# A change to a kernel

A Trainium2 kernel in Tile. Each change is traced through the code before it is run; then its result is given, and at the end why.

## The inputs

From the reference program:

~~~python
D_MODEL = 2048
BATCH = 1
SEQ = 256
DEPTH = 2
N_MIXERS = 2
N_SSM_LAYERS = (DEPTH + 1) // 2
N_ATTN_LAYERS = DEPTH // 2
SSM_EXPAND = 2
D_INNER = SSM_EXPAND * D_MODEL
SSM_HEAD_DIM = 64
SSM_HEADS = D_INNER // SSM_HEAD_DIM
SSM_GROUPS = 8
SSM_STATE = 128
CONV_WIDTH = 4
CHUNK = 128
CONV_DIM = D_INNER + 2 * SSM_GROUPS * SSM_STATE
IN_PROJ_DIM = D_INNER + CONV_DIM + SSM_HEADS
ATTN_GROUPS = ((128, 1), (512, 4), (2048, 16))
N_ATTN_GROUPS = len(ATTN_GROUPS)
HEADS_PER_GROUP = 16
ATTN_HEAD_DIM = 64
ATTN_WIDTH = HEADS_PER_GROUP * ATTN_HEAD_DIM
QKV_DIM = 3 * N_ATTN_GROUPS * ATTN_WIDTH
D_FF = 4 * D_MODEL
EPS = 1e-5
kernel_name = "hybrid_ssd_dilated_alibi_trunk"
_drawn_inputs = setup_inputs
def setup_inputs(seed: int = 0) -> dict:
    key = jax.random.key(seed)
    ks = jax.random.split(key, 20)
    f32 = jnp.float32
    nS, nA, L = N_SSM_LAYERS, N_ATTN_LAYERS, DEPTH
    def normal(k, shape, scale):
        return jax.random.normal(k, shape, f32) * scale
    x = jax.random.normal(ks[0], (BATCH, SEQ, D_MODEL), f32)
    norm_mix = 1.0 + normal(ks[1], (L, D_MODEL), 0.02)
    norm_mlp = 1.0 + normal(ks[2], (L, D_MODEL), 0.02)
    ssm_w_in = normal(ks[3], (nS, D_MODEL, IN_PROJ_DIM), D_MODEL ** -0.5)
    ssm_conv_w = normal(ks[4], (nS, CONV_WIDTH, CONV_DIM), CONV_WIDTH ** -0.5)
    ssm_conv_b = normal(ks[5], (nS, CONV_DIM), 0.02)
    dt0 = jnp.exp(jax.random.uniform(ks[6], (nS, SSM_HEADS), f32,
                                     math.log(1e-3), math.log(1e-1)))
    ssm_dt_bias = dt0 + jnp.log(-jnp.expm1(-dt0))
    ssm_a_log = jnp.log(jax.random.uniform(ks[7], (nS, SSM_HEADS), f32, 1.0, 16.0))
    ssm_d = 1.0 + normal(ks[8], (nS, SSM_HEADS), 0.02)
    ssm_norm_w = 1.0 + normal(ks[9], (nS, D_INNER), 0.02)
    ssm_w_out = normal(ks[10], (nS, D_INNER, D_MODEL), D_INNER ** -0.5)
    attn_w_qkv = normal(ks[11], (nA, D_MODEL, QKV_DIM), D_MODEL ** -0.5)
    attn_w_o = normal(ks[12], (nA, ATTN_WIDTH, D_MODEL), ATTN_WIDTH ** -0.5)
    mlp_w1 = normal(ks[13], (L, D_MODEL, D_FF), D_MODEL ** -0.5)
    mlp_w2 = normal(ks[14], (L, D_FF, D_MODEL), D_FF ** -0.5)
    final_norm = 1.0 + normal(ks[15], (D_MODEL,), 0.02)
    return {"x": x, "norm_mix": norm_mix, "norm_mlp": norm_mlp,
            "ssm_w_in": ssm_w_in, "ssm_conv_w": ssm_conv_w, "ssm_conv_b": ssm_conv_b,
            "ssm_dt_bias": ssm_dt_bias, "ssm_a_log": ssm_a_log, "ssm_d": ssm_d,
            "ssm_norm_w": ssm_norm_w, "ssm_w_out": ssm_w_out,
            "attn_w_qkv": attn_w_qkv, "attn_w_o": attn_w_o,
            "mlp_w1": mlp_w1, "mlp_w2": mlp_w2, "final_norm": final_norm}
def setup_inputs(seed=0):
    import zlib
    import numpy as np
    out = dict(_drawn_inputs(seed))
    spreads = {}
    factors = {'norm_mlp': 2.763, 'ssm_d': 5.63, 'ssm_norm_w': 3.545, 'final_norm': 2.749}
    for name, (base, spread) in spreads.items():
        noise = np.random.default_rng([zlib.crc32(name.encode()), seed]).standard_normal(out[name].shape)
        drawn = base * np.exp(spread * noise) if base else spread * noise
        out[name] = __import__('jax').numpy.asarray(drawn.astype(out[name].dtype))
    for name, factor in factors.items():
        out[name] = (out[name] * factor).astype(out[name].dtype)
    return out
~~~

## The kernel

This version passes the check below. Parts that the changes do not touch are left out, as marked.

~~~python
import math
from contextlib import ExitStack
import concourse.bass as bass
import concourse.tile as tile
from concourse import mybir
from concourse._compat import with_exitstack
F32 = mybir.dt.float32
F32R = mybir.dt.float32r
AF = mybir.ActivationFunctionType
ALU = mybir.AluOpType
AX = mybir.AxisListType
P = 128
S = 256
NH = S // P
D = 2048
KT = D // P
EPS = 1e-5
G = 8
HG = 8
HD = 64
NHEAD = G * HG
GW = HG * HD
CW = 4
NVEC = 2 * P + NHEAD + 34 + G * 6 * (CW + 1)
AG = 3
AH = 16
NHP = AH // 2
DILATION = (1, 4, 16)
WINDOW = (128, 512, 2048)
FAR = 3.0e38
DFF = 4 * D
FC = 8
# ... lines 33 to 50 stand in the diff
    plan += [("o", kq, j) for kq in range(2) for j in range(4)]
    plan += mlp_plan(1)
    return plan
CHUNK_ORDER = ("1a U0 1b U1 5a U2 5b 3a U3 3b U4 6a U5 6b 7a U6 7b 2a 4a U7 2b 4b").split()
PRODUCTS = {
# ... lines 56 to 61 stand in the diff
        if c + 1 < FC:
            for item in CHUNK_ORDER:
                if item[0] == "U":
                    plan.append(("w1", layer, c + 1, int(item[1])))
                else:
                    plan.append(("w2", layer, c, item))
        else:
            plan += [("w2", layer, c, j, q) for j in range(4) for q in range(2)]
    return plan
@with_exitstack
def hybrid_trunk_kernel(ctx: ExitStack, tc: tile.TileContext, a: dict, out: bass.AP):
    nc = tc.nc
    const = ctx.enter_context(tc.tile_pool(name="const", bufs=1))
    wts = ctx.enter_context(tc.tile_pool(name="wts", bufs=1))
    work = ctx.enter_context(tc.tile_pool(name="work", bufs=1))
    psum = ctx.enter_context(tc.tile_pool(name="psum", bufs=1, space=bass.MemoryType.PSUM))
    dram = ctx.enter_context(tc.tile_pool(name="dram", bufs=1, space=bass.MemoryType.DRAM))
    class Slots:
        def __init__(self, n):
            self.order, self.user = list(range(n)), {}
        def peek(self, among):
            return next(k for k in self.order if k in among)
        def use(self, k, i=None):
            self.order.remove(k)
            self.order.append(k)
            self.user[k] = i
            return k
    banks_of, raws, splits = Slots(8), Slots(3), Slots(4)
    def bank(name, among):
        k = banks_of.use(banks_of.peek(among))
        return psum.tile([P, 512], F32, tag=f"b{k}", name=name, bufs=1)
    def mm_bank(name):
        return bank(name, range(4))
    def sm_bank(name):
        return bank(name, range(4, 8))
    x_res = const.tile([P, NH, D], F32, name="x_res")
    gains = const.tile([P, 4, KT], F32, name="gains")
    ident = const.tile([P, P], F32, name="ident")
# ... lines 100 to 103 left out
    ssq_junk = const.tile([P, 512], F32, name="ssq_junk")
    nc.vector.memset(ssq_junk, 0.0)
    def warm(n):
        ps = sm_bank("warm")
        for _ in range(n):
            nc.tensor.matmul(ps, ssq_junk[:, :P], ssq_junk, start=True, stop=True)
    warm(2)
    plan = unit_plan()
    ready, load, high, low = {}, {}, {}, {}
    mlp_pool, sums_of, stage = [None], {}, [None]
    cursor = [0, 0]
    latest = [None]
    def source(u):
        kind = u[0]
        if kind == "in":
            return a["w_in"][u[1] * 10 + u[2]], 2048
        if kind == "dt":
# ... lines 121 to 126 stand in the diff
            return a["w_v"][u[1] * 4 + u[2]], 1536
        if kind == "o":
            return a["w_o"][u[1] * 4 + u[2]], 2048
        if kind == "w1":
            return a["w1"][(u[1] * FC + u[2]) * 8 + u[3]], 2048
        if len(u) == 4:
            q, j = PRODUCTS[u[3][0]][1:3]
            j += 2 * (u[3][1] == "b")
        else:
            j, q = u[3:]
        return a["w2"][((u[1] * FC + u[2]) * 4 + j) * 2 + q], 2048
    def begins(u):
        if u[0] in ("w1", "qk", "dt") or u[0] == "in" and u[2] < 6:
            return 16, 32
# ... lines 141 to 165 stand in the diff
        wh = pool.tile([P, 2048 + 16], F32R, tag=f"wh{k}", name=f"wh{i}", bufs=1)[:, at_h:at_h + 2048]
        wl = pool.tile([P, 2048 + 48], F32R, tag=f"wl{k}", name=f"wl{i}", bufs=1)[:, at_l:at_l + 2048]
        ready[i] = (wh, wl)
        for k0, k1 in zip((0, *ends), ends):
# ... lines 170 to 179 stand in the diff
                    a = sums_of["A" + item[1]]
                    nc.vector.tensor_tensor(a[:, c], a[:, c], raw[:, c], ALU.add)
                if how == "sum":
                    high[i] = nc.scalar.activation(wh[:, c], raw[:, c], AF.Copy, scale=-1.0).ins
                    low[i] = nc.vector.scalar_tensor_tensor(
                        wl[:, c], raw[:, c], -1.0, wh[:, c].bitcast(F32),
                        op0=ALU.mult, op1=ALU.subtract).ins
                else:
                    high[i] = nc.scalar.activation(wh[:, c], raw[:, c], AF.Copy).ins
                    low[i] = nc.vector.tensor_tensor(wl[:, c], raw[:, c], wh[:, c].bitcast(F32),
                                                     ALU.subtract).ins
            yield
    def take(*u):
        i = cursor[0]
        assert plan[i] == u, (plan[i], u)
        cursor[0] += 1
        while cursor[1] < len(plan) and splits.user.get(split_slot(cursor[1]), -1) < i:
            for _ in fetch(cursor[1], (8, 16) if cursor[1] < 6 else (16,)):
                pass
            cursor[1] += 1
        return ready.pop(i)
    def cols_units(us, xs, names, cuts=(), first=False, between=None, made=None):
        ws = [take(*u) for u in us]
        banks = made or [mm_bank(name) for name in names]
        ends = (0, *cuts, KT)
        for k0, k1 in zip(ends, ends[1:]):
            for (wh, wl), ps in zip(ws, banks):
                order = [(kt, part) for kt in range(k0, k1) for part in range(2)]
# ... lines 208 to 219 left out
    def cols_many(us, xs, names, cuts=(12,)):
        banks = cols_units(us[:2], xs, names[:2], cuts, first=True)
# ... lines 222 to 224 left out
    def cols_sum(ps, name, tot=None):
        cross = work.tile([P, S], F32, tag="cross", name=name + "x", bufs=2)
# ... lines 227 to 231 left out
    def rows_unit(banks, us, lhs, k0, nk, n, first, last):
        ws = [take(*u) for u in us]
        kn = nk * len(us)
        for m in range(NH):
            t = slice(m * P, (m + 1) * P)
            for i in range(kn):
                wh, wl = ws[i // nk]
                c = slice((i % nk) * n, (i % nk + 1) * n)
                st, sp = first and i == 0, last and i == kn - 1
                hi, lo = lhs(k0 + i, 0, t), lhs(k0 + i, 1, t)
                nc.tensor.matmul(banks[m][:, :n], hi, wh[:, c], start=st, stop=False)
                nc.tensor.matmul(banks[m][:, :n], hi, wl[:, c], start=False, stop=False)
                latest[0] = nc.tensor.matmul(banks[m][:, :n], lo, wh[:, c], start=False, stop=sp).ins
    def add_residual(banks, j):
        for m in range(NH):
            xc = x_res[:, m, j * 512:(j + 1) * 512]
            nc.vector.tensor_tensor(xc, banks[m], xc, ALU.add)
    def root(dst, ssq, n, name):
        t = work.tile([P, NH], F32, tag="root", name=name, bufs=2)
        k = ssq.shape[-1]
        nc.vector.tensor_scalar(t[:, :k], ssq, 1.0 / n, EPS, ALU.mult, ALU.add)
        nc.gpsimd.tensor_tensor(dst, t[:, :k], halfpow[:, :k], ALU.pow)
# ... lines 254 to 263 left out
        ps = sm_bank(name + "b")
# ... lines 265 to 269 left out
    class Normed:
        def __init__(self, i):
            self.i, self.name = i, f"xn{i}"
            self.xs = None
        def begin(self):
            self.ssq = work.tile([P, NH, 4], F32, tag="ssq", name=self.name + "q", bufs=2)
            self.xs = work.tile([P, KT, 2, S], F32R, tag="xs", name=self.name, bufs=1)
# ... lines 277 to 291 left out
        def factors(self, tot=None):
# ... lines 293 to 296 left out
            self.rs = work.tile([P, NH], F32, tag="rs", name=name + "r", bufs=2)
            root(self.rs, tot, D, name + "rt")
            self.rb = along_rows(self.rs, name)
    def step_on(nx, j):
        if nx is not None:
            with tc.high_priority():
                nx.chunk(j)
    def ssm(nx):
        sp = stage[0] = ctx_ssm.enter_context(tc.tile_pool(name="ssm", bufs=1))
        n0 = Normed(0)
        n0.begin()
        xs = n0.xs
        loads = [fetch(0, (1, 4, 8, 12, 16)), fetch(1, (4, 8, 12, 16)), fetch(2, (4, 8, 12, 16))]
        cursor[1] = 3
        at = 0
# ... lines 312 to 322 stand in the diff
                for q in range(q0, q1):
                    split_x(xs, 4 * j + q, t_x[:, q, :], g0)
                next(loads[0])
            next(loads[1])
            next(loads[2])
            at += hi
        nc.sync.dma_start(gains, a["gains"])
        nc.sync.dma_start(ident, a["ident"])
        vecs = sp.tile([P, -(-NVEC // 16) * 16], F32, name="vecs")[:, :NVEC]
        nc.sync.dma_start(vecs, a["ssm_vecs"])
        tri, lastrow = vecs[:, :P], vecs[:, P:2 * P]
        dskip, normw = vecs[:, 2 * P:2 * P + NHEAD], vecs[:, 2 * P + NHEAD:2 * P + NHEAD + 32]
        hcols = vecs[:, 2 * P + NHEAD + 32:2 * P + NHEAD + 34]
        convw = vecs[:, 2 * P + NHEAD + 34:].rearrange("p (c k) -> p c k", k=CW + 1)
        lhs_x = lambda k, part, t: xs[:, k, part, t]
        sums = sp.tile([P, 4 * S], F32, tag="ab", name="xsq", bufs=1)
# ... lines 339 to 351 left out
        sm = {}
        def steps():
            ps = cols_units([("dt",)], xs, ["dt"])[0]
            tot = cols_sum(ps, "dt")
            raw = sp.tile([P, P], F32, tag="dtraw", name="dtraw")
# ... lines 357 to 390 left out
                             start=True, stop=True)
            acs = sp.tile([P, NH, NHEAD], F32, name="acs")
            nc.vector.tensor_copy(acs.rearrange("p m h -> p (m h)"), ps[:, :P])
            pt = sm_bank("acsT")
            nc.tensor.transpose(pt[:, :P], acs.rearrange("p m h -> p (m h)"), ident)
            acsT = e
            nc.scalar.activation(acsT, pt[:, :P], AF.Copy)
            scratch = dram.tile([NH, NHEAD * P], F32, name="acs_rows")
            nc.scalar.dma_start(scratch.rearrange("m (h t) -> (m h) t", h=NHEAD), acsT)
            pl = sm_bank("acslast")
            nc.tensor.matmul(pl[:, :NHEAD], lastrow, acs[:, 0, :], start=True, stop=True)
            dec = sp.tile([P, NHEAD], F32, name="dec")
            nc.vector.tensor_tensor(dec, pl[:, :NHEAD], acs[:, 0, :], ALU.subtract)
            nc.scalar.activation(dec, dec, AF.Exp)
# ... lines 405 to 411 stand in the diff
            if tot is None:
                tot = cols_sum(ps, name)
            up = upad[(g * 6 + u) % len(upad)]
            nc.vector.tensor_tensor(up[:, 3:], tot, n0.rb, ALU.mult)
            cw = convw[:, g * 6 + u, :]
            acc = sp.tile([P, S], F32, tag="acc", name=name + "a", bufs=2)
            nc.scalar.activation(acc, up[:, 3:], AF.Copy, scale=cw[:, 3:4])
            for k in (2, 1, 0):
                nc.vector.scalar_tensor_tensor(acc, up[:, k:k + S], cw[:, k:k + 1], acc,
                                               op0=ALU.mult, op1=ALU.add)
            o = sp.tile([P, S], F32, tag="conv", name=name + "o", bufs=7)
            nc.scalar.activation(o, acc, AF.Silu, bias=cw[:, 4:5])
            return o
        def split(src, n, tag, name):
            t = sp.tile([P, 2, n], F32R, tag=tag, name=name, bufs=2 if n == P else 1)
            nc.scalar.activation(t[:, 0], src, AF.Copy)
            nc.vector.tensor_tensor(t[:, 1], src, t[:, 0].bitcast(F32), ALU.subtract)
            return t
        def cross(ps, lhs, rhs):
# ... lines 431 to 439 stand in the diff
                with tc.high_priority():
                    ps = sm_bank("xn0q")
                    for m in range(NH):
                        nc.tensor.matmul(ps[:, m:m + 1], sums[:, m * P:(m + 1) * P], tri[:, P - 1:],
                                         start=(m == 0), stop=True, skip_group_check=True)
                    n0.factors(ps[:, :NH])
                tots = [cols_sum(made[u], names[u]) for u in range(2)] + 4 * [None]
                with tc.issue_after(latest[0]):
                    made += cols_units(us[4:5], xs, names[4:5])
                ch = [conv_tile(g, u, made[u], tots[u]) for u in range(5)]
                with tc.issue_after(latest[0]):
# ... lines 451 to 593 stand in the diff
        nc.scalar.dma_start(dist, a["dist"])
        xs, rs, rb = xn.xs, xn.rs, xn.rb
        lhs_x = lambda k, part, t: xs[:, k, part, t]
        oT = ap.tile([P, NHP, 2, S], F32R, name="oT")
        def in_order(make):
            with tc.issue_after(latest[0]):
                return make()
        def scores(hp, hl, qa, ka, kl):
            slope = -alibi_slope(0, 2 * hp + hl)
            out = []
            def matmuls(ps, at, g, qb):
                qs, nk = slice(qb * P, (qb + 1) * P), (qb + 1) * P
                for first, k in ((True, ka), (False, kl)):
                    latest[0] = nc.tensor.matmul(ps[:, at:at + nk], qa[g, hl][:, qs], k[g, hl][:, :nk],
                                                 start=first and at == 0, stop=not first,
                                                 skip_group_check=True).ins
# ... lines 610 to 718 left out
        before = None
# ... lines 720 to 736 left out
    def mlp(layer, pool, xn, done):
        xs, rs, rb = xn.xs, xn.rs, xn.rb
        mlp_pool[0] = pool
        left, right = slice(0, P), slice(P, S)
# ... lines 741 to 743 left out
        class Chunk:
            def __init__(self, c):
                name = f"{layer}_{c}"
                self.c = c
                self.a1 = [pool.tile([P, 4, 2, P], F32R, tag="a1", name="a1" + name, bufs=2)]
                self.a2 = pool.tile([P, 4, 2, S], F32R, tag="a2", name="a2" + name, bufs=2)
                self.r = pool.tile([P, 8, S], F32, tag="r", name="r" + name, bufs=1)
# ... lines 751 to 765 left out
            def plain(self, k, part, t):
                if k < 4:
                    return self.a1[t.start // P][:, k, part]
                return self.a2[:, k - 4, part, t]
            def combine(self):
                r, c = self.r, self.c
                a11, a12, a21, a22 = r[:, :4, left], r[:, 4:, left], r[:, :4, right], r[:, 4:, right]
                parts = {}
                def split(k, t):
                    parts[k] = pool.tile([P, 4, 2, P], F32R, tag="s" + k, name=f"sp{layer}_{c}_{k}", bufs=1)
                    nc.scalar.activation(parts[k][:, :, 0], t, AF.Copy)
                    nc.vector.tensor_tensor(parts[k][:, :, 1], t, parts[k][:, :, 0].bitcast(F32),
                                            ALU.subtract)
# ... lines 779 to 788 left out
                return {"1": lambda i, part: self.a1[0][:, i, part],
                        "2": lambda i, part: self.a2[:, i, part, left],
                        "4": lambda i, part: self.a2[:, i, part, right],
                        **{k: lambda i, part, t=t: t[:, i, part] for k, t in parts.items()}}
        def product(c, item, ps, lhs, first):
            wh, wl = take("w2", layer, c, item)
            with tc.issue_after(latest[0]):
                for i in range(4):
                    n = slice(i * 512, (i + 1) * 512)
                    for part, w in ((0, wh), (0, wl), (1, wh)):
                        latest[0] = nc.tensor.matmul(
                            ps, lhs(i, part), w[:, n], start=(first and i == 0 and part == 0 and w is wh),
                            stop=(i == 3 and part == 1), skip_group_check=True).ins
        cur = Chunk(0)
        us, names = [("w1", layer, 0, u) for u in range(8)], [f"h{layer}_0_{u}" for u in range(8)]
# ... lines 804 to 812 stand in the diff
            nxt = Chunk(c + 1)
            for item in CHUNK_ORDER:
                if item[0] == "U":
                    u, name = int(item[1]), f"h{layer}_{c + 1}_{item[1]}"
                    ps = in_order(lambda: cols_units([("w1", layer, c + 1, u)], xs, [name], first=True,
# ... lines 818 to 824 stand in the diff
                if first:
                    banks[key] = bank(f"p{key}{layer}_{c}", [place[key]])
                product(c, item, banks[key], of[item[0]], first)
                if not kept or c == FC - 2:
                    j += 2 * (item[1] == "b")
                    xc = x_res[:, m, j * 512:(j + 1) * 512]
                    nc.vector.tensor_tensor(xc, xc, banks[key], op)
            cur = nxt
        c = FC - 1
        cur.complete()
        lhs = cur.plain
        for j in range(4):
            banks = [mm_bank(f"d{layer}_{c}_{j}_{m}") for m in range(NH)]
            us = [("w2", layer, c, j, q) for q in range(2)]
# ... lines 839 to 848 left out
    with tc.tile_pool(name="mlp0", bufs=1) as pool:
# ... lines 850 to 852 left out
    with tc.tile_pool(name="mlp1", bufs=1) as pool:
# ... lines 854 to 857 left out
        def gained(j):
            if j == 0:
                fin.append(pool.tile([P, D], F32, tag="Ba", name="fin", bufs=1))
# ... lines 861 to 910 left out
    order = []
# ... lines 912 to 918 left out
    w1 = np.stack([cols(f["mlp_w1"][l]) for l in range(2)])
    w2 = np.stack([rows(f["mlp_w2"][l], 4, 512).reshape(FC, 2, 4, P, 2048).transpose(0, 2, 1, 3, 4)
                   for l in range(2)])
# ... lines 922 to 925 left out
    tri = (t[:, None] <= t[None, :]).astype(np.float32)
# ... lines 927 to 965 left out
~~~

## The check

Each version is built for the chip and then run in the instruction-level simulator with its race detector on. The run must end, and the outputs must be finite and agree with the reference within bounds. A version can fail by a data race, a semaphore race, a deadlock, NaN or inf, wrong values, a read of memory that it has not written, or a refusal by the build. The simulator fills memory that was never written with NaN and refuses most reads of bytes that still belong to an earlier tile. Tile gives a tile its slot at its first write; tiles of one tag take their slots in the order in which the code first writes them, while other ready work may be reordered; a deadlock over slots is found when the kernel is built.

## Change 1, to the kernel above

~~~diff
--- before.py
+++ after.py
@@ -33,18 +33,26 @@
 def alibi_slope(g, h):
     n = AG * AH
     return float(2.0 ** (-8.0 * (g * AH + h + 1) / n))
+GROUP_ORDER = {
+    1: "c0 c1 c2 c3 c4 y c5 z0 z1 z2 z3 t f",
+    2: "c0 c1 c2 y c3 c4 c5 t f z0 p z1 z2 z3",
+    **{g: "c0 c1 1 c2 y c3 5 c4 3 c5 t 6 f z0 7 z1 2 z2 4 z3" + " p" * (g % 2 == 0) for g in range(3, 7)},
+    7: "c0 c1 1 c2 y c3 5 c4 3 c5 t 6 f z0 7 z1 2 z2 4 z3",
+    8: "1 o60 y o61 5 o62 3 o63 t 6 7 o70 2 o71 4 o72 o73",
+}
+GROUP_ORDER = {g: order.split() for g, order in GROUP_ORDER.items()}
 def unit_plan():
-    plan = []
-    pairs = {3: (0, 1), 5: (2, 3)}
-    for g in range(G):
-        plan += [("in", g, u) for u in range(6)]
-        if g == 0:
-            plan.append(("dt",))
-        plan += [("in", g, u) for u in range(6, 10)]
-        if g in pairs:
-            plan += [("out", gg, j) for j in range(4) for gg in pairs[g]]
-    for gs in ((4, 5), (6,), (7,)):
-        plan += [("out", gg, j) for j in range(4) for gg in gs]
+    plan = [("in", 0, u) for u in range(6)] + [("dt",)] + [("in", 0, u) for u in range(6, 10)]
+    for g, order in GROUP_ORDER.items():
+        for item in order:
+            if item[0] == "c":
+                plan.append(("in", g, int(item[1])))
+            elif item[0] == "z":
+                plan.append(("in", g, 6 + int(item[1])))
+            elif item[0] == "o":
+                plan.append(("out", int(item[1]), int(item[2])))
+            elif item.isdigit():
+                plan.append(("wq", (g - 3) // 2, item, "ab"[(g - 3) % 2]))
     plan += mlp_plan(0)
     for hp in range(NHP):
         plan += [("qk", hp, u) for u in range(6)] + [("v", hp, u) for u in range(4)]
@@ -56,6 +64,9 @@
     "1": ("A", 0, 0, "load"), "5": ("A", 0, 1, "add"), "6": ("A", 1, 1, "add"), "4": ("A", 1, 0, "sum"),
     "3": ("B", 1, 1, "load"), "7": ("B", 0, 1, "add"), "2": ("raw", 1, 0, "load"),
 }
+PUT = {"1": ("x", 0, 0, ALU.add), "6": ("x", 0, 1, ALU.subtract), "7": ("x", 1, 1, ALU.add),
+       "4": ("x", 1, 0, ALU.subtract), "5": ("w", 1, 1, ALU.add), "3": ("w", 0, 1, ALU.subtract),
+       "2": ("z", 0, 0, ALU.add)}
 def mlp_plan(layer):
     plan = [("w1", layer, 0, u) for u in range(8)]
     for c in range(FC):
@@ -121,6 +132,9 @@
             return a["w_dt"], 2048
         if kind == "out":
             return a["w_out"][u[1] * 4 + u[2]], 2048
+        if kind == "wq":
+            q, j = PRODUCTS[u[2]][1:3]
+            return a["w_out"][(2 * u[1] + q) * 4 + j + 2 * (u[3] == "b")], 2048
         if kind == "qk":
             return a["w_qk"][u[1] * 6 + u[2]], 2048
         if kind == "v":
@@ -141,25 +155,33 @@
         return (16, 0) if u[0] in ("in", "v") else (0, 48)
     def chunked(i):
         return plan[i][0] == "w1" and plan[i][2] > 0 or plan[i][0] == "w2" and len(plan[i]) == 4
+    quads = [i for i, u in enumerate(plan) if u[0] == "wq"]
+    def few(i):
+        return chunked(i) or quads[0] <= i <= quads[-1]
     def split_slot(i):
         return splits.peek(range(4 if chunked(i) else 3))
     def fetch(i, ends=(16,)):
         src, n = source(plan[i])
-        item = plan[i][3] if plan[i][0] == "w2" and len(plan[i]) == 4 else None
-        where, _, _, how = PRODUCTS[item[0]] if item else ("raw", 0, 0, "load")
+        kind = plan[i][0]
+        item = plan[i][3] if kind == "w2" and len(plan[i]) == 4 else None
+        if kind == "wq":
+            where, _, _, how = PRODUCTS[plan[i][2]]
+        else:
+            where, _, _, how = PRODUCTS[item[0]] if item else ("raw", 0, 0, "load")
+        key = where + (item[1] if item else "")
         if where == "raw":
-            k = raws.use(raws.peek(range(2 if chunked(i) else 3)))
+            k = raws.use(raws.peek(range(2 if few(i) else 3)))
             raw = wts.tile([P, 2048], F32, tag=f"raw{k}", name=f"raw{i}", bufs=1)
         elif how == "load":
-            if where + item[1] == "Aa":
+            if key in ("A", "Aa"):
                 pool, tag = wts, f"raw{raws.use(2)}"
             else:
-                pool, tag = mlp_pool[0], where + item[1]
-            raw = pool.tile([P, 2048], F32, tag=tag, name=f"{where}{item[1]}{i}", bufs=1)
+                pool, tag = mlp_pool[0] if item else stage[0], key
+            raw = pool.tile([P, 2048], F32, tag=tag, name=f"{key}{i}", bufs=1)
         else:
-            raw = sums_of[where + item[1]]
+            raw = sums_of[key]
         if where != "raw":
-            sums_of[where + item[1]] = raw
+            sums_of[key] = raw
         k = splits.use(split_slot(i), i)
         pool = wts if k < 3 else mlp_pool[0]
         at_h, at_l = begins(plan[i])
@@ -170,10 +192,10 @@
             c = slice(k0 * n // 16, k1 * n // 16)
             if how == "load":
                 load[i] = nc.sync.dma_start(raw[:, c], src[:, c]).ins
-            elif how == "add":
+            elif how == "add" or kind == "wq":
                 nc.gpsimd.dma_start(raw[:, c], src[:, c], accum_op=ALU.add)
             with ExitStack() as order:
-                if plan[i][0] in ("w1", "w2"):
+                if kind in ("w1", "w2") or few(i):
                     order.enter_context(tc.issue_after(high[i - 1]))
                     order.enter_context(tc.issue_after(low[i - 1]))
                 if item and item[0] == "2":
@@ -312,11 +334,13 @@
         xt = []
         for j in range(4):
             n = KT if j == 0 else 0
-            t = sp.tile([P, n + (8 if j else 4) * S], F32, tag="y3t", name=f"xt0_{j}", bufs=4)
             if j == 0:
+                t, sq = sp.tile([P, n + 4 * S], F32, tag="B", name="xt0_0", bufs=1), None
                 g0 = t[:, :KT]
+            else:
+                t, sq = (sp.tile([P, 4 * S], F32, tag="op", name=f"xt{k}_{j}", bufs=7) for k in range(2))
             t_x = t[:, n:n + 4 * S].rearrange("p (q t) -> p q t", q=4)
-            xt.append((t[:, n:n + 4 * S], t[:, 4 * S:] if j else None))
+            xt.append((t[:, n:n + 4 * S], sq))
             for q0, q1 in ((0, 1), (1, 4)) if j == 0 else ((0, 4),):
                 lo, hi = q0 * S + (n if q0 else 0), q1 * S + n
                 (nc.scalar if j == 0 and q0 else nc.sync).dma_start(t[:, lo:hi], a["xT"][:, at + lo:at + hi])
@@ -405,7 +429,8 @@
             nc.vector.tensor_tensor(dec, dec, dt[:, 0, :], ALU.mult)
             eacs = sp.tile([P, NHEAD], F32, name="eacs")
             nc.scalar.activation(eacs, acs[:, 1, :], AF.Exp)
-            sm.update(dt=dt, acs=acs, scratch=scratch, ddt=dec, eacs=eacs)
+            nc.vector.tensor_scalar(acs, acs, -1.0, None, ALU.mult)
+            sm.update(dt=dt, less=acs, scratch=scratch, ddt=dec, eacs=eacs)
         y3 = {}
         def conv_tile(g, u, ps, tot=None):
             name = f"c{g}_{u}"
@@ -431,9 +456,15 @@
             nc.tensor.matmul(ps, lhs[:, 0], rhs[:, 0], start=True, stop=False)
             nc.tensor.matmul(ps, lhs[:, 0], rhs[:, 1], start=False, stop=False)
             nc.tensor.matmul(ps, lhs[:, 1], rhs[:, 0], start=False, stop=True)
-        def group(g, before):
-            us, names = [("in", g, u) for u in range(6)], [f"c{g}_{u}" for u in range(6)]
-            if g == 0:
+        def put_in_order(make):
+            with tc.issue_after(latest[0]):
+                return make()
+        class Group:
+            def __init__(self, g):
+                self.g, self.ch, self.banks = g, [], None
+            def begin(self):
+                g = 0
+                us, names = [("in", g, u) for u in range(6)], [f"c{g}_{u}" for u in range(6)]
                 made = cols_units(us[:3], xs, names[:3], (1, 4, 8, 12), between=lambda: warm(1))
                 with tc.issue_after(latest[0]):
                     made += cols_units(us[3:4], xs, names[3:4])
@@ -451,143 +482,219 @@
                     made += cols_units(us[5:], xs, names[5:])
                 ch.append(conv_tile(g, 5, made[5]))
                 steps()
-            else:
-                ch = []
-                for u in range(6):
-                    ch.append(conv_tile(g, u, cols_units([us[u]], xs, [names[u]], first=(u < 2))[0]))
-                    if u == (4 if g == 1 else 2):
-                        next(before, None)
-            banks = [mm_bank(f"z{g}_{m}") for m in range(NH)]
-            for q in range(4):
-                rows_unit(banks, [("in", g, 6 + q)], lhs_x, 4 * q, 4, 512, q == 0, q == 3)
-                if q == (3 if g == 1 else 1) and before is not None:
-                    next(before, None)
-            if g == 0:
-                with tc.issue_after(load[12]):
+                self.ch = ch
+            def features(self, u):
+                g, name = self.g, f"c{self.g}_{u}"
+                unit = lambda made=None: cols_units([("in", g, u)], xs, [name], first=(u < 2), made=made)[0]
+                if g >= 3:
+                    ps = put_in_order(lambda: unit([bank(name, (0, 1))]))
+                else:
+                    ps = unit()
+                self.ch.append(conv_tile(g, u, ps))
+            def gate(self, q):
+                g = self.g
+                if q == 0:
+                    among = (0, 1) if g >= 3 else range(4)
+                    self.banks = [bank(f"z{g}_{m}", among) for m in range(NH)]
+                unit = lambda: rows_unit(self.banks, [("in", g, 6 + q)], lhs_x, 4 * q, 4, 512, q == 0, q == 3)
+                if g >= 3:
+                    put_in_order(unit)
+                else:
+                    unit()
+                if q == 3:
+                    self.zs = []
                     for m in range(NH):
-                        nc.sync.dma_start(x_res[:, m, :], a["x"][m * P:(m + 1) * P, :])
-            zs = []
+                        z = sp.tile([P, GW], F32, tag="z", name=f"zs{g}_{m}", bufs=2)
+                        nc.scalar.activation(z, self.banks[m], AF.Silu, scale=n0.rs[:, m:m + 1])
+                        self.zs.append(z)
+            def first(self):
+                g, ch = self.g, self.ch
+                ab = sp.tile([P, NH, HG, P], F32, tag="ab", name=f"ab{g}", bufs=1)
+                rows = sm["scratch"][:, g * HG * P:(g + 1) * HG * P]
+                nc.scalar.dma_start(ab.rearrange("p m h t -> p m (h t)"),
+                                    rows.unsqueeze(0).to_broadcast([P, NH, HG * P]))
+                hs = slice(g * HG, (g + 1) * HG)
+                bT, cT = ch[4], ch[5]
+                def bc(v):
+                    return v.unsqueeze(2).to_broadcast([P, HG, HD])
+                def heads(t):
+                    return t.rearrange("p (h d) -> p h d", h=HG)
+                ps = sm_bank(f"cb{g}")
+                for m in range(NH):
+                    t = slice(m * P, (m + 1) * P)
+                    nc.tensor.matmul(ps[:, t], bT[:, t], cT[:, t], start=(m == 0), stop=True,
+                                     skip_group_check=True)
+                cb = sp.tile([P, NH, P], F32, tag="cb", name=f"cbm{g}", bufs=1)
+                nc.vector.tensor_tensor(cb, ps[:, :S].rearrange("p (m l) -> p m l", m=NH),
+                                        tri[:, None, :].to_broadcast([P, NH, P]), ALU.mult)
+                es = []
+                for m in range(NH):
+                    e = ab[:, m]
+                    for h in range(HG):
+                        av = sm["less"][:, m, g * HG + h:g * HG + h + 1]
+                        nc.scalar.activation(e[:, h], e[:, h], AF.Exp, bias=av)
+                    nc.vector.scalar_tensor_tensor(e, e, FAR, cb[:, m:m + 1, :].to_broadcast([P, HG, P]),
+                                                   op0=ALU.min, op1=ALU.mult)
+                    es.append(e)
+                xdt, xd = [], []
+                for m in range(NH):
+                    ps = sm_bank(f"xt{g}_{m}")
+                    for c in range(4):
+                        nc.tensor.transpose(ps[:, c * P:(c + 1) * P], ch[c][:, m * P:(m + 1) * P], ident)
+                    t = sp.tile([P, GW], F32, tag="xdt", name=f"xdt{g}_{m}", bufs=2)
+                    nc.vector.tensor_tensor(heads(t), heads(ps), bc(sm["dt"][:, m, hs]), ALU.mult)
+                    xdt.append(t)
+                    t = sp.tile([P, GW], F32, tag="xd", name=f"xd{g}_{m}", bufs=2)
+                    nc.vector.tensor_tensor(heads(t), heads(ps), bc(dskip[:, hs]), ALU.mult)
+                    xd.append(t)
+                    if m == 0:
+                        t = sp.tile([P, GW], F32, tag="yo", name=f"xdd{g}", bufs=1)
+                        nc.vector.tensor_tensor(heads(t), heads(ps), bc(sm["ddt"][:, hs]), ALU.mult)
+                        xdd = split(t, GW, "xdd", f"xdds{g}")
+                ps = sm_bank(f"bt{g}")
+                nc.tensor.transpose(ps[:, :P], bT[:, :P], ident)
+                btok = split(ps[:, :P], P, "bs", f"btok{g}")
+                cs = split(cT[:, P:], P, "bs", f"cs{g}")
+                self.kept = es, xdt, xd, xdd, btok, cs
+            def second(self):
+                g, zs = self.g, self.zs
+                es, xdt, xd, xdd, btok, cs = self.kept
+                hs = slice(g * HG, (g + 1) * HG)
+                def bc(v):
+                    return v.unsqueeze(2).to_broadcast([P, HG, HD])
+                def heads(t):
+                    return t.rearrange("p (h d) -> p h d", h=HG)
+                ps = sm_bank(f"st{g}")
+                cross(ps, btok, xdd)
+                state = split(ps, GW, "xdd", f"state{g}")
+                ys = []
+                for m in range(NH):
+                    ps = sm_bank(f"y{g}_{m}")
+                    for h in range(HG):
+                        for c in range(2):
+                            l = slice(c * 64, (c + 1) * 64)
+                            nc.tensor.matmul(ps[l, h * HD:(h + 1) * HD], es[m][:, h, l],
+                                             xdt[m][:, h * HD:(h + 1) * HD], start=(h == 0), stop=True,
+                                             skip_group_check=True)
+                    y = xd[m]
+                    nc.vector.tensor_tensor(y, ps, y, ALU.add)
+                    if m == 1:
+                        ps = sm_bank(f"yo{g}")
+                        cross(ps, cs, state)
+                        yo = sp.tile([P, GW], F32, tag="yo", name=f"yos{g}", bufs=1)
+                        nc.vector.tensor_tensor(heads(yo), heads(ps), bc(sm["eacs"][:, hs]), ALU.mult)
+                        nc.vector.tensor_tensor(y, y, yo, ALU.add)
+                    nc.vector.tensor_tensor(y, y, zs[m], ALU.mult)
+                    sq = sp.tile([P, 1], F32, tag="sq", name=f"sq{g}_{m}", bufs=2)
+                    nc.scalar.activation(ssq_junk, y, AF.Square, accum_out=sq)
+                    rq = sp.tile([P, 1], F32, tag="rq", name=f"rq{g}_{m}", bufs=2)
+                    root(rq, sq, GW, f"rt{g}_{m}")
+                    nc.scalar.activation(y, y, AF.Copy, scale=rq)
+                    ys.append(y)
+                self.ys = ys
+            def third(self):
+                g = self.g
+                if g < 6:
+                    y3[g] = sp.tile([P, 4, S], F32, tag="yT", name=f"yT{g}", bufs=2)
+                else:
+                    tag, n = ("yT", 2) if g == 6 else ("op", 7)
+                    y3[g] = [sp.tile([P, 4, 2, P], F32R, tag=tag, name=f"y3t{g}_{m}", bufs=n)
+                             for m in range(NH)]
+                for c2 in range(2):
+                    ps = sm_bank(f"yT{g}_{c2}")
+                    for q in range(2):
+                        c = 2 * c2 + q
+                        for m in range(NH):
+                            nc.tensor.transpose(ps[:, q * S + m * P:q * S + (m + 1) * P],
+                                                self.ys[m][:, c * P:(c + 1) * P], ident)
+                    for q in range(2):
+                        c = 2 * c2 + q
+                        w = normw[:, g * 4 + c:g * 4 + c + 1]
+                        if g < 6:
+                            nc.scalar.activation(y3[g][:, c], ps[:, q * S:(q + 1) * S], AF.Copy, scale=w)
+                            continue
+                        for m in range(NH):
+                            src = ps[:, q * S + m * P:q * S + (m + 1) * P]
+                            hi, lo = (y3[g][m][:, c, part] for part in range(2))
+                            nc.scalar.activation(hi, src, AF.Copy, scale=w)
+                            nc.vector.scalar_tensor_tensor(lo, src, w, hi.bitcast(F32),
+                                                           op0=ALU.mult, op1=ALU.subtract)
+        def operands(pair):
+            left, right = slice(0, P), slice(P, S)
+            y0, y1 = y3[2 * pair], y3[2 * pair + 1]
+            a11, a21, a12, a22 = y0[:, :, left], y0[:, :, right], y1[:, :, left], y1[:, :, right]
+            of = {k: sp.tile([P, 4, 2, P], F32R, tag="op", name=f"op{pair}_{k}", bufs=7) for k in "1536724"}
+            def parts(k, t):
+                nc.scalar.activation(of[k][:, :, 0], t, AF.Copy)
+                nc.vector.tensor_tensor(of[k][:, :, 1], t, of[k][:, :, 0].bitcast(F32), ALU.subtract)
+            parts("1", a11)
+            parts("4", a22)
+            nc.vector.tensor_tensor(a22, a21, a22, ALU.subtract)
+            parts("5", a22)
+            nc.vector.tensor_tensor(a21, a11, a21, ALU.add)
+            nc.vector.scalar_tensor_tensor(a11, a22, -1.0, a11, op0=ALU.mult, op1=ALU.subtract)
+            parts("2", a12)
+            nc.vector.scalar_tensor_tensor(a12, a12, -1.0, a11, op0=ALU.mult, op1=ALU.subtract)
+            parts("3", a12)
+            parts("6", a11)
+            parts("7", a21)
+            return of
+        of, sums7 = {}, {}
+        def product(pair, item, half):
+            key, m, j, op = PUT[item]
+            if item in "152":
+                name = f"q{key}{pair}{half}"
+                sums7[key] = sm_bank(name) if key == "z" else bank(name, (2,) if key == "x" else (3,))
+            ps = sums7[key]
+            def matmuls():
+                wh, wl = take("wq", pair, item, half)
+                lhs = of[pair][item]
+                for i in range(4):
+                    n = slice(i * 512, (i + 1) * 512)
+                    for part, w in ((0, wh), (0, wl), (1, wh)):
+                        latest[0] = nc.tensor.matmul(
+                            ps, lhs[:, i, part], w[:, n],
+                            start=(item in "152" and i == 0 and part == 0 and w is wh),
+                            stop=(i == 3 and part == 1), skip_group_check=True).ins
+            put_in_order(matmuls)
+            j += 2 * (half == "b")
+            xc = x_res[:, m, j * 512:(j + 1) * 512]
+            nc.vector.tensor_tensor(xc, xc, ps, op)
+        def plain(g, j):
+            banks = [bank(f"wo{g}_{j}_{m}", (0, 1)) for m in range(NH)]
+            lhs = lambda k, part, t: y3[g][t.start // P][:, k, part]
+            put_in_order(lambda: rows_unit(banks, [("out", g, j)], lhs, 0, 4, 512, True, True))
+            add_residual(banks, j)
+            if g == 7:
+                step_on(nx, j)
+        cur = Group(0)
+        cur.begin()
+        for q in range(4):
+            cur.gate(q)
+        with tc.issue_after(load[12]):
             for m in range(NH):
-                z = sp.tile([P, GW], F32, tag="z", name=f"zs{g}_{m}", bufs=2)
-                nc.scalar.activation(z, banks[m], AF.Silu, scale=n0.rs[:, m:m + 1])
-                zs.append(z)
-            ab = sp.tile([P, NH, HG, P], F32, tag="ab", name=f"ab{g}", bufs=1)
-            rows = sm["scratch"][:, g * HG * P:(g + 1) * HG * P]
-            nc.scalar.dma_start(ab.rearrange("p m h t -> p m (h t)"),
-                                rows.unsqueeze(0).to_broadcast([P, NH, HG * P]))
-            hs = slice(g * HG, (g + 1) * HG)
-            bT, cT = ch[4], ch[5]
-            def bc(v):
-                return v.unsqueeze(2).to_broadcast([P, HG, HD])
-            def heads(t):
-                return t.rearrange("p (h d) -> p h d", h=HG)
-            ps = sm_bank(f"cb{g}")
-            for m in range(NH):
-                t = slice(m * P, (m + 1) * P)
-                nc.tensor.matmul(ps[:, t], bT[:, t], cT[:, t], start=(m == 0), stop=True,
-                                 skip_group_check=True)
-            cb = sp.tile([P, NH, P], F32, tag="cb", name=f"cbm{g}", bufs=1)
-            nc.vector.tensor_tensor(cb, ps[:, :S].rearrange("p (m l) -> p m l", m=NH),
-                                    tri[:, None, :].to_broadcast([P, NH, P]), ALU.mult)
-            es = []
-            for m in range(NH):
-                e = ab[:, m]
-                for h in range(HG):
-                    av = sm["acs"][:, m, g * HG + h:g * HG + h + 1]
-                    nc.vector.tensor_scalar(e[:, h], e[:, h], av, 0.0, ALU.subtract, ALU.min)
-                es.append(e)
-            for m in range(NH):
-                nc.scalar.activation(es[m], es[m], AF.Exp)
-            for m in range(NH):
-                nc.vector.tensor_tensor(es[m], es[m], cb[:, m:m + 1, :].to_broadcast([P, HG, P]),
-                                        ALU.mult)
-            xdt, xd = [], []
-            for m in range(NH):
-                ps = sm_bank(f"xt{g}_{m}")
-                for c in range(4):
-                    nc.tensor.transpose(ps[:, c * P:(c + 1) * P], ch[c][:, m * P:(m + 1) * P], ident)
-                t = sp.tile([P, GW], F32, tag="xdt", name=f"xdt{g}_{m}", bufs=2)
-                nc.vector.tensor_tensor(heads(t), heads(ps), bc(sm["dt"][:, m, hs]), ALU.mult)
-                xdt.append(t)
-                t = sp.tile([P, GW], F32, tag="xd", name=f"xd{g}_{m}", bufs=2)
-                nc.vector.tensor_tensor(heads(t), heads(ps), bc(dskip[:, hs]), ALU.mult)
-                xd.append(t)
-                if m == 0:
-                    t = sp.tile([P, GW], F32, tag="yo", name=f"xdd{g}", bufs=1)
-                    nc.vector.tensor_tensor(heads(t), heads(ps), bc(sm["ddt"][:, hs]), ALU.mult)
-                    xdd = split(t, GW, "xdd", f"xdds{g}")
-            ps = sm_bank(f"bt{g}")
-            nc.tensor.transpose(ps[:, :P], bT[:, :P], ident)
-            btok = split(ps[:, :P], P, "bs", f"btok{g}")
-            cs = split(cT[:, P:], P, "bs", f"cs{g}")
-            yield
-            ps = sm_bank(f"st{g}")
-            cross(ps, btok, xdd)
-            state = split(ps, GW, "xdd", f"state{g}")
-            ys = []
-            for m in range(NH):
-                ps = sm_bank(f"y{g}_{m}")
-                for h in range(HG):
-                    for c in range(2):
-                        l = slice(c * 64, (c + 1) * 64)
-                        nc.tensor.matmul(ps[l, h * HD:(h + 1) * HD], es[m][:, h, l],
-                                         xdt[m][:, h * HD:(h + 1) * HD], start=(h == 0), stop=True,
-                                         skip_group_check=True)
-                y = xd[m]
-                nc.vector.tensor_tensor(y, ps, y, ALU.add)
-                if m == 1:
-                    ps = sm_bank(f"yo{g}")
-                    cross(ps, cs, state)
-                    yo = sp.tile([P, GW], F32, tag="yo", name=f"yos{g}", bufs=1)
-                    nc.vector.tensor_tensor(heads(yo), heads(ps), bc(sm["eacs"][:, hs]), ALU.mult)
-                    nc.vector.tensor_tensor(y, y, yo, ALU.add)
-                nc.vector.tensor_tensor(y, y, zs[m], ALU.mult)
-                sq = sp.tile([P, 1], F32, tag="sq", name=f"sq{g}_{m}", bufs=2)
-                nc.scalar.activation(ssq_junk, y, AF.Square, accum_out=sq)
-                rq = sp.tile([P, 1], F32, tag="rq", name=f"rq{g}_{m}", bufs=2)
-                root(rq, sq, GW, f"rt{g}_{m}")
-                nc.scalar.activation(y, y, AF.Copy, scale=rq)
-                ys.append(y)
-            yield
-            y3t = sp.tile([P, 4, 2, S], F32R, tag="y3t", name=f"y3t{g}", bufs=4)
-            for c2 in range(2):
-                ps = sm_bank(f"yT{g}_{c2}")
-                for q in range(2):
-                    c = 2 * c2 + q
-                    for m in range(NH):
-                        nc.tensor.transpose(ps[:, q * S + m * P:q * S + (m + 1) * P],
-                                            ys[m][:, c * P:(c + 1) * P], ident)
-                for q in range(2):
-                    c = 2 * c2 + q
-                    w = normw[:, g * 4 + c:g * 4 + c + 1]
-                    src = ps[:, q * S:(q + 1) * S]
-                    nc.scalar.activation(y3t[:, c, 0, :], src, AF.Copy, scale=w)
-                    nc.vector.scalar_tensor_tensor(y3t[:, c, 1, :], src, w,
-                                                   y3t[:, c, 0, :].bitcast(F32),
-                                                   op0=ALU.mult, op1=ALU.subtract)
-            y3[g] = y3t
-        def project(gs, nxt=None, before=None):
-            for j in range(4):
-                banks = [mm_bank(f"wo{gs[0]}_{j}_{m}") for m in range(NH)]
-                for g in gs:
-                    lhs = lambda k, part, t, g=g: y3[g][:, k, part, t]
-                    rows_unit(banks, [("out", g, j)], lhs, 0, 4, 512, g == gs[0], g == gs[-1])
-                add_residual(banks, j)
-                step_on(nxt, j)
-                if before is not None and j in (0, 3):
-                    next(before, None)
-        before = None
-        for g in range(G):
-            cur = group(g, before)
-            next(cur)
+                nc.sync.dma_start(x_res[:, m, :], a["x"][m * P:(m + 1) * P, :])
+        cur.first()
+        for g, order in GROUP_ORDER.items():
             before = cur
-            if g == 3:
-                project((0, 1))
-            if g == 5:
-                project((2, 3))
-        project((4, 5), before=before)
-        project((6,))
-        project((7,), nx)
+            cur = Group(g)
+            for item in order:
+                if item[0] == "c":
+                    cur.features(int(item[1]))
+                elif item[0] == "z":
+                    cur.gate(int(item[1]))
+                elif item == "y":
+                    before.second()
+                elif item == "t":
+                    before.third()
+                elif item == "f":
+                    cur.first()
+                elif item == "p":
+                    of[(g - 2) // 2] = operands((g - 2) // 2)
+                elif item[0] == "o":
+                    plain(int(item[1]), int(item[2]))
+                else:
+                    product((g - 3) // 2, item, "ab"[(g - 3) % 2])
     def attention(xn, nx):
         ap = stage[0] = ctx_att.enter_context(tc.tile_pool(name="att", bufs=1))
         dist = ap.tile([P, AG, 3, P], F32, name="dist")
@@ -804,9 +911,6 @@
         for u, ps in enumerate(cols_many(us, xs, names)):
             cur.evacuate(u, ps)
         banks = {}
-        put = {"1": ("x", 0, 0, ALU.add), "6": ("x", 0, 1, ALU.subtract), "7": ("x", 1, 1, ALU.add),
-               "4": ("x", 1, 0, ALU.subtract), "5": ("w", 1, 1, ALU.add), "3": ("w", 0, 1, ALU.subtract),
-               "2": ("z", 0, 0, ALU.add)}
         place = {"wa": 2, "wb": 3, "xa": 4, "xb": 5, "za": 7, "zb": 3}
         for c in range(FC - 1):
             of = cur.combine()
@@ -818,7 +922,7 @@
                                                      made=[bank(name, (0, 1, 6))])[0])
                     nxt.evacuate(u, ps)
                     continue
-                key, m, j, op = put[item[0]]
+                key, m, j, op = PUT[item[0]]
                 key += item[1]
                 kept = key == "za"
                 first = item[0] in "15" or item[0] == "2" and not (kept and c > 0)
~~~

### Trace

1. Hunks in order.
- `GROUP_ORDER`, `unit_plan`: new unit order, with "wq" units in groups 3 to 8.
- `PUT`: the MLP table moved to module level.
- `source`: "wq" reads `w_out[(2*pair+q)*4 + j + 2*(b)]`.
- `few`, `fetch`: raw0/raw1 only inside the quad range; sum "A" in raw2, sum "B" in ssm tag "B".
- `fetch` body: accumulating DMA for every non-load "wq"; `issue_after` chain on `high`/`low`.
- `xt` tiles: tag "B" (bufs 1) and "op" (bufs 7) replace "y3t".
- `steps`: `acs` negated in place, stored as `less`.
- `Group` class: banks (0,1) for g≥3; new decay `Exp` with bias, then min with `FAR` and mult by `cb`; tags "yT", "op".
- `operands`, `product`, `plain`, driver loop: banks 2, 3, `sm_bank`.
- MLP: `put` renamed `PUT`.

2. Plan against `take`. Group 0 takes in 0..5, dt, 6..9; the plan head matches. Each later item maps to the same tuple in plan and driver, and `"o60".isdigit()` is not reached. `(g-3)//2` gives pair 0 for g=3,4, pair 1 for 5,6, pair 2 for 7,8. `of[0]` is built at "p" of g=2, `of[1]` at g=4, `of[2]` at g=6, each after that order's "t" has made `y3[1]`, `y3[3]`, `y3[5]`. In g=8, `o60` needs `y3[6]` ("t" of g=7) and `o70` follows "t". The assertion holds.

3. Negation of `acs`. Its readers (transpose, `pl` matmul, `dec`, `eacs`) are written before the `tensor_scalar`, so Tile orders the overwrite after them. `scratch` comes from `acsT`, the un-negated copy. A [P,1] pointer bias on ScalarE is legal.

4. The new decay. Old: `min(e - av, 0)`, then Exp, never above 1. New: `activation(e[:, h], e[:, h], AF.Exp, bias=av)` gives exp(acs[t] − acs[p]) with p the partition and t the column, unclamped. `tri[p, t] = (p <= t)` keeps t ≥ p, where the exponent is ≤ 0 because `acs` falls along the chunk. For t < p the exponent is positive. Can it overflow? fp32 exp overflows above about 88.7. Across a chunk the exponent reaches 127 × mean(dt) × A, so mean(dt)·A > 0.7 suffices. The lines that form dt (357 to 390) are left out; the inputs give `ssm_dt_bias` as the inverse softplus of dt0, and the projection of a normed input adds unit variance. For small dt0, mean dt is about dt0·e^0.5 = 1.65·dt0. A head with dt0 = 0.05 and A = 10 gives 0.8 per step, about 105 over the chunk. The condition dt0·A > about 0.45 needs dt0 > 0.028 at A = 16; integrating over log-uniform dt0 and uniform A gives roughly one head in ten. Among 64 heads and 2 chunks, several overflow. The Exp therefore writes +inf into `ab` at large p, small t.

5. What follows the inf. `scalar_tensor_tensor(e, e, FAR, cb, op0=ALU.min, op1=ALU.mult)` computes min(inf, 3e38) = 3e38 first. `cb` is `ps * tri`, a finite value times 0, so ±0 for t < p. The product is ±0, not NaN. For t ≥ p the factor is ≤ 1 up to rounding, as before. So `es` is finite and right when the matmuls read it; the inf lives in SBUF between two instructions, as ScalarE output and VectorE input. The check names "NaN or inf" as a failure, so this intermediate counts against the version. Whether the simulator stops on an inf that is later clamped, the Trainium skill does not say.

6. Weight sums. Order 1,5,3,6,7,2,4. "A": 1 loads B11, 5 adds B12, 6 adds B22; "B": 3 loads B22, 7 adds B12; 2 loads raw B21. In the MLP, item 2 adds raw into A on VectorE under `if item and ...`; for "wq" `item` is None, so that is skipped, and `how == "add" or kind == "wq"` makes item 4 accumulate B21 (q=1, j=0) by GpSimd DMA, which the Trainium skill's "DMA: Bandwidth & Descriptors" allows for SWDGE. Item 4 splits −(B11+B12+B22+B21). No term is doubled.

7. Operands. op1 = a11, op4 = a22, op5 = a21−a22, a21 becomes a11+a21, a11 becomes −(a21−a22)−a11 = op6, op2 = a12, op3 = −a12−op6, op7 = a11+a21. Write u = a21−a22+a11. Then P6 = −u(B11+B12+B22), P5 = (a21−a22)(B11+B12), P3 = (u−a12)B22.
- C12 = −(P1+P6) − (P5+P3) = a11·B12 + u·B22 − (u−a12)·B22 = a11·B12 + a12·B22. Correct.
- C11 = P1+P2 = a11·B11 + a12·B21. Correct.
- C22 = P5 + P1+P6+P7: B11 terms cancel, B12 leaves a21, B22 leaves a22. Correct.
- C21 = −(P1+P6+P7+P4): B11 leaves a21, B12 and B22 cancel, B21 leaves a22. Correct.

8. PSUM. "x" holds bank 2 through 1,6,7,4 and "w" bank 3 through 5,3, with `start` only on 1, 5, 2. For g≥3 features, gate and `plain` use (0,1), everything else 4..7, so no foreign `start=True` clears banks 2 or 3. Group 2's gate may still hold 2 or 3; its Silu at z3 releases them before product 1 of g=3. The hardware allows a synchronised read of a partial sum mid-group, by the Trainium skill's "PSUM — Partial Sum Buffer", and the product matmuls carry `skip_group_check=True`.

9. Slots. "op": six `xt` tiles first, freed after the start. `operands(1)` stands after item 4 of g=4, the last reader of pair 0, and needs no weight fetch. In g=8, `y3[7]` wants two "op" slots at "t"; op1, op5, op3 have been consumed by then. "yT" (bufs 2): `y3[2]` is written in g=3 after `operands(0)` freed 0 and 1; `y3[6]` takes both slots in g=7 after `operands(2)`. "z" (bufs 2): group g writes at z3, after `before.second()`. "conv" (bufs 7): group 1's "f" comes last in g=1, freeing six tiles without needing group 2. No cycle among these.

10. Raw slots. "A" takes raw2 at item 1 and is read until item 4; `few` keeps other loads on raw0/1. Next group's item 1 takes raw2 again after c0, c1 (in g=8 right after z3 of g=7), when item 4's split is done. "B" first holds `xt0_0` with `g0`, read only at the start of `ssm`. The `issue_after(high[i-1])` chain follows fetch order, which is also prefetch order.

11. Space. Removed: y3t, 4 × 8 KiB = 32 KiB per partition. Added: B 8, op 7 × 4 = 28, yT 2 × 4 = 8, total 44 KiB. Net growth is 12 KiB; pools are partly left out, so the total cannot be formed.

12. Weighing. Plan, algebra, banks and slots close. One fault is met on every schedule: the unclamped Exp overflows for heads with large dt·A, from the first such group's `first()`. The `ALU.min` with `FAR` keeps the final output finite, so a pass remains possible if only outputs are examined, and the 12 KiB growth is an unmeasured risk. The forecast is an inf on the way, in `ab`.

Verdict before the run: it produces NaN or inf (chance of passing: 38 in 100).

### Result

The version produced NaN or inf.

~~~text
NonfiniteError: dt.float32@ab0_742_set:[[2048, 128], [1, 128]]_acted has 112 nonfinite elements, 0.68359375%
~~~

## Trying a fix

Step 4 found it: `ab0` is the `ab` tile of group 0, and 112 of the 128 × 128 elements of one head's `Exp` output, 0.68359375%, are nonfinite. The exponent needs its bound of 0 before `Exp`; one `max` against `less` over all heads keeps the fused bias.

~~~diff
--- before.py
+++ after.py
@@ -531,7 +531,9 @@
                 for m in range(NH):
                     e = ab[:, m]
+                    floor = sm["less"][:, m, hs].unsqueeze(2).to_broadcast([P, HG, P])
+                    nc.vector.scalar_tensor_tensor(e, e, -1.0, floor, op0=ALU.mult, op1=ALU.max)
                     for h in range(HG):
                         av = sm["less"][:, m, g * HG + h:g * HG + h + 1]
-                        nc.scalar.activation(e[:, h], e[:, h], AF.Exp, bias=av)
+                        nc.scalar.activation(e[:, h], e[:, h], AF.Exp, bias=av, scale=-1.0)
                     nc.vector.scalar_tensor_tensor(e, e, FAR, cb[:, m:m + 1, :].to_broadcast([P, HG, P]),
                                                    op0=ALU.min, op1=ALU.mult)
~~~

The vector line stores max(-acs[t], -acs[p]). With `scale=-1.0` and bias -acs[p], `Exp` sees min(acs[t] - acs[p], 0), so its output stays at most about 1, and kept elements are unchanged. It adds one VectorE instruction per `m`, 16 in all, and no tile. The remaining risk is a later fault that the first stop hid, in the seven-product projection or its weight sums; the trace closes both, so a pass is likely. Chance of passing: 85 in 100.

The patched version passed the check.

The run confirms that holding the exponent at 0 before `Exp` removes the overflow (not run on a chip), so the patch cures the fault. It keeps the fused bias, but each `m` gets one more VectorE instruction, which its `Exp` calls must await. `ALU.min` with `FAR` now has nothing left to bound; the run does not test whether it could be dropped.

## Why change 1 failed

The deciding rule comes from the message: an activation's result is checked for nonfinite values as it is produced, so a bound in the next instruction comes too late. Before the change, `ALU.min` with 0.0 stood ahead of `Exp`.

By the code, min(inf, `FAR`) times the zero in `cb` is zero, so likely only the checker objects (not run on a chip).

The trace in hindsight. Step 4 decided it and holds. It rested on left-out dt lines and an estimate from the input distributions; its integral recomputes to about 0.13 of heads, and the first run shows an overflow already in group 0. The doubt in steps 5 and 12, whether an inf that is later clamped stops the run, is settled: it does. Step 11 left the space total unformed; the build accepted the 12 KiB growth. The patched version differs from the failing one only in the decay lines, so the plan, algebra, banks and slots of steps 2 and 6 to 10 held in the simulator. No second fault showed.

To carry over. When a change moves a clamp or mask from before an Exp to after it, estimate the largest argument over the masked-out entries too, from the input ranges, and compare it with 88.7. The simulator rejects an inf in an activation's result even if the next instruction would remove it.
